# A change to a kernel

A Trainium2 kernel in raw Bass. Each change is traced through the code before it is run; then its result is given, and at the end why.

## The inputs

From the reference program:

~~~python
D_MODEL = 1024
BATCH = 1
SEQ = 512
DEPTH = 2
DEC_BATCH = 8
DEC_SEQ = 4
PAST_LEN = 2048
PAGE_SIZE = 128
NSA_HEADS = 8
NSA_KV_HEADS = 2
NSA_GROUP = NSA_HEADS // NSA_KV_HEADS
NSA_HD = 64
CMP_LEN = 32
CMP_STRIDE = 16
CMP_HIDDEN = 128
SEL_LEN = 64
N_SEL = 8
WINDOW = 512
Q_BLOCK = 128
ROPE_DIMS = NSA_HD // 4
ROPE_THETA = 500000.0
ML_HEADS = 4
ML_HD = 128
ML_W = ML_HEADS * ML_HD
ML_CHUNK = 64
CONV_W = 4
XA_HEADS = 4
XA_HD = 64
N_MEM = 256
D_FF = 4 * D_MODEL
EPS = 1e-6
NSA_Q_W = NSA_HEADS * NSA_HD
NSA_KV_W = 6 * NSA_KV_HEADS * NSA_HD
NSA_G_W = 3 * NSA_HEADS
COL_SPLITS = (NSA_Q_W, NSA_KV_W, NSA_G_W, 2 * ML_W, ML_W, ML_W, 2 * ML_HEADS)
IN_W = sum(COL_SPLITS)
MIX_W = NSA_Q_W + ML_W
kernel_name = 'nsa_mlstm_hymba_decode_step'
~~~

The reference program's inputs, by name, type and shape:

~~~text
x_prompt: float32 [1, 512, 1024]
x_sample: float32 [8, 4, 1024]
mem_prompt: float32 [1, 256, 1024]
cache_nsa_kv: float32 [160, 128, 2, 4, 2, 64]
cache_win_kv: float32 [2, 8, 512, 2, 2, 64]
cache_mem_kv: float32 [2, 8, 256, 2, 4, 64]
state_mlstm_C: float32 [2, 8, 4, 128, 128]
state_mlstm_n: float32 [2, 8, 4, 128]
state_mlstm_m: float32 [2, 8, 4]
state_conv: float32 [2, 8, 3, 1024]
page_table: int32 [8, 16]
norm_mix_g: float32 [2, 1024]
w_in: float32 [2, 1024, 3360]
nsa_qn_g: float32 [2, 64]
nsa_kn_g: float32 [2, 3, 64]
cmp_pos: float32 [2, 2, 32, 64]
cmp_w1: float32 [2, 2, 2048, 128]
cmp_w2: float32 [2, 2, 128, 64]
ml_conv_w: float32 [2, 4, 1024]
ml_conv_b: float32 [2, 1024]
ml_gate_b: float32 [2, 8]
ml_hn_g: float32 [2, 128]
w_out: float32 [2, 1024, 1024]
norm_xa_g: float32 [2, 1024]
norm_mem_g: float32 [2, 1024]
xa_wq: float32 [2, 1024, 256]
xa_wkv: float32 [2, 1024, 512]
xa_qn_g: float32 [2, 64]
xa_kn_g: float32 [2, 64]
xa_wo: float32 [2, 256, 1024]
norm_mlp_g: float32 [2, 1024]
mlp_w1: float32 [2, 1024, 4096]
mlp_w2: float32 [2, 4096, 1024]
~~~

## The kernel

This version passes the check below. Parts that the changes do not touch are left out, as marked.

~~~python
from contextlib import ExitStack
import numpy as np
import concourse.bass as bass
from concourse import mybir
F32 = mybir.dt.float32
I32 = mybir.dt.int32
ALU = mybir.AluOpType
ACT = mybir.ActivationFunctionType
AX = mybir.AxisListType
P = 128
D = 1024
KT = D // P
SEQ, DB, DS = 512, 8, 4
NS = DB * DS
TP = SEQ // P
TT = TP + 1
TOK = SEQ + NS
# ... lines 18 to 21 left out
HEADS, G, HG, HD = 8, 2, 4, 64
# ... lines 23 to 37 left out
ZQ, ZK, ZV, ZO, ZG, ZI = 0, 512, 1280, 1280 + MH * MV, 1792 + MH * MV, 1816 + MH * MV
# ... lines 39 to 58 left out
CH_AT = {}
# ... lines 60 to 70 left out
SLOT_AT = {1: 0, 0: 4224, 2: 8320, 3: 12416}
RING_W = 16512
POS_AT = 4096
LAST_AT = 4608
# ... lines 75 to 78 left out
SLOT, ORDER = dict(RING), [n for n, _ in RING]
FIRST_LOADS, SECOND_LOADS = ORDER[:ORDER.index("w1_1")], ORDER[ORDER.index("w1_1"):]
def slot_users():
    before, last = {}, {}
    for n in ORDER:
        before[n] = last.get(SLOT[n])
# ... lines 85 to 90 left out
class Stage:
    def __init__(self):
        self.parts = {}
# ... lines 94 to 99 left out
def build(nc, din, dout, staged):
    before = slot_users()
    with ExitStack() as ctx:
# ... lines 103 to 130 left out
        ps = ctx.enter_context(nc.psum_tensor("ps", [P, 8, 512], F32))
# ... lines 132 to 136 left out
        ropf = arena[:, _o:_o + KT * TOK]
        qkf = arena[:, _o + KT * TOK:_o + 2 * KT * TOK]
# ... lines 139 to 142 left out
        ident = cs("id")
# ... lines 144 to 168 left out
        def slot(n):
            at = LAST_AT if n == f"u{DB - 1}" else SLOT_AT[SLOT[n]]
# ... lines 171 to 178 left out
        class Chain:
            def __init__(self, done):
                self.done, self.count = done, 0
            def __call__(self, eng):
                def link(ins):
                    self.count += 1
                    ins.then_inc(self.done, 1)
                    eng.wait_ge(self.done, self.count)
# ... lines 187 to 249 left out
        def fill_ring(sp, l, loads):
            for n in loads:
# ... lines 252 to 268 left out
                if n in CH_AT:
                    at, w = CH_AT[n]
# ... lines 271 to 294 left out
        def load_ahead(sp, l, n, arrives):
            w, at = CH_AT[n][1], {"in4": 0, "qk0": CH_AT["in4"][1]}[n]
# ... lines 297 to 341 left out
        def projection_stage(stage, units, needs, norm, padding, after):
# ... lines 343 to 345 left out
            nth, cnt, steps = [], {"a": 0, "d": 0}, []
# ... lines 347 to 406 left out
        class TileNorm:
            def __init__(self, name, order, banks, gain_ready=None):
                self.squares, self.root, self.rows_ok, self.turned, self.out_a, self.out_d = [sem(f"{name}_{n}") for n in
                    ("squares", "root", "rows_ready", "turned", "copied_a", "copied_d")]
                self.order, self.gain_ready = order, gain_ready
                self.half = [ps[:, b, :].rearrange("p (k t) -> p k t", k=4) for b in banks]
# ... lines 413 to 437 left out
            def copy_a(self, act, n):
                t = self.order[n]
                act.wait_ge(self.turned, 2 * n + 1)
                nc.scalar.copy(hT[:, 0:4, t * P:t * P + P], self.half[0]).then_inc(self.out_a, 1)
# ... lines 442 to 468 left out
        def head_squares(link, v, c, tiles, scratch):
# ... lines 470 to 472 left out
            at = c + h * tiles.start
# ... lines 474 to 650 left out
        class Compression:
            PARTS = 6
            def __init__(self):
                self.prod, self.even_out, self.sums_ok, self.odd_ok, self.even_ok, self.hid_ok = [sem(f"compress_{n}") for n in
                    ("products", "even_copied", "pairs_added", "odd_ready", "even_ready", "hidden_ready")]
                self.pr2, self.ev2, self.weights_ok = [sem(f"compress_{n}") for n in ("outputs", "evicted", "weights_added")]
                self.xhid_ok, self.xpr2, self.xev2 = [sem(f"pcmp_{n}") for n in ("hidden_ready", "outputs", "evicted")]
                self.w1 = slot("cmpw").rearrange("p (k h j n) -> p k h j n", k=2, h=2, j=8)
                self.wsum = ring[:, WSUM_AT:WSUM_AT + 2048].rearrange("p (k j n) -> p k j n", k=2, j=8)
                self.w2 = pr("w2").rearrange("p (k d) -> p k d", k=2)
                self.hid = hTf[:, 3584:3584 + 8 * NC_S].rearrange("p (k b g c) -> p k b g c", k=2, b=2, g=G)
                self.xhid = hTf[:, 4896:4896 + 4 * NC_P].rearrange("p (k g c) -> p k g c", k=2, g=G)
                self.even, self.odd = hTf[:, 4608:4896], ropf[:, 3784:4072]
                self.part = 0
                read_at.update({f"u{u}": (self.prod, 3 * u + 3) for u in range(DB)})
                read_at["cmpw"] = read_at["cst"] = (self.prod, 3 * DB)
            def span(self, u):
                at, main, n = {0: (0, 0, 33), 1: (POS_AT, 8, 33), 6: (0, 0, 36), 7: (LAST_AT, 0, 36)}.get(
                    u, (SLOT_AT[1 - u % 2], 0, 32))
                return at, main, n
            def pages(self, u, j, odd, main=False):
                at, skip, n = self.span(u)
                if main and u < 2:
                    at, n = at + 16 * skip, 32
# ... lines 675 to 736 left out
            def take_even(self, act, u):
# ... lines 738 to 741 left out
                nc.scalar.copy(self.even[:, 0:n], ps[:, 5, 0:n]).then_inc(self.even_out, 1)
# ... lines 743 to 761 left out
            def add_pairs(self, dve, u):
                at, skip, n = self.span(u)
                if u < 2:
                    at, n = at + 16 * skip, 32
# ... lines 766 to 770 left out
            def take_odd(self, dve, link, u):
# ... lines 772 to 779 left out
                if u < 2:
                    dve.wait_ge(self.odd_ok, u + 1)
                    at = (256, 1)[u]
# ... lines 783 to 814 left out
        def mlstm_gates(l):
# ... lines 816 to 862 left out
            def scan_rows(dve, link):
# ... lines 864 to 882 left out
                nc.vector.tensor_tensor(n4(av), m3.to_broadcast([MH, DB, DS]), s4(grow), ALU.subtract).then_inc(ex, 1)
# ... lines 884 to 900 left out
        def prompt_mlstm(l, comp):
            gb, s_ok, kt, num, c_ok, w_ok, e_ok, p_ok, kw_ok, h_ok, cc_ok = [sem(f"mlp_{n}") for n in
# ... lines 903 to 905 left out
            def Pb(h, st, a, b):
                o = 1280 * (h % 2) + PB_AT[st] - P * st
                return hTf[:, o + a:o + b]
# ... lines 909 to 964 left out
            def _(act):
                link = act_chain(act)
                def exponent(h, st):
                    act.wait_ge(w_ok, 5 * h + st + 1)
                    w = W(TP * h + st)[:, st * P:SEQ]
                    nc.scalar.activation(w, w, ACT.Exp, scale=-1.0).then_inc(e_ok, 1)
                def state_weights(h):
                    act.wait_ge(w_ok, 5 * h + 5)
                    nc.scalar.activation(wpcol[:, h, :], wpcol[:, h, :], ACT.Exp).then_inc(e_ok, 1)
# ... lines 974 to 1001 left out
            def _(dve):
# ... lines 1003 to 1009 left out
                def probabilities(h, st):
                    u = TP * h + st
                    dve.wait_ge(e_ok, 5 * h + st + 1)
# ... lines 1013 to 1029 left out
                for h in range(MH):
# ... lines 1031 to 1035 left out
                    dve.wait_ge(e_ok, 5 * h + 5)
# ... lines 1037 to 1071 left out
        def sample_mlstm(l, comp):
# ... lines 1073 to 1077 left out
            kw, pT, tmp, decB, qm = (ropf[0:NS, 2592:2720], ropf[0:NS, 2720:2752], ropf[0:NS, 2752:2881],
# ... lines 1079 to 1086 left out
            def _(pe):
                pe.wait_ge(n_ld, 16)
                v = z[0:NS, TP, :]
                for h in range(MH):
# ... lines 1091 to 1097 left out
                    nc.tensor.transpose(ps[0:NS, 1, 128:256], qkT[:, MH + h, SEQ:TOK], ident).then_inc(gb, 1)
# ... lines 1099 to 1146 left out
            def _(dve):
                link = dve_chain(dve)
                dve.wait_ge(n_ld, 16)
                for h in range(MH):
# ... lines 1151 to 1159 left out
                    nc.vector.tensor_tensor(
                        vm, z[0:NS, TP, ZV + MV * h:ZV + MV * h + MD].rearrange("p (o d) -> p o d", o=1)
                        .to_broadcast([NS, DB, MD]),
                        oh.rearrange("p (b o) -> p b o", o=1).to_broadcast([NS, DB, MD]), ALU.mult).then_inc(dv, 1)
                    dve.wait_ge(ia, h + 1)
                    link(nc.vector.tensor_scalar(tmp, inter, ascol[:, h:h + 1], None, ALU.mult))
                    nc.vector.tensor_tensor(tmp, chunk, tmp, ALU.add).then_inc(taken, 1)
# ... lines 1167 to 1209 left out
        def prep_stage(l):
            tp, ea, ed = sem("prep_turned"), sem("prep_copied_a"), sem("prep_copied_d")
            heads_of = lambda t: ps[:, 3 * (t % 2), :]
# ... lines 1213 to 1237 left out
            def _(act):
                link = act_chain(act)
                act.wait_ge(cst_st[0], 32)
                for t in range(TT):
# ... lines 1242 to 1247 left out
                    nc.scalar.copy(o, i).then_inc(ea, 1)
# ... lines 1249 to 1259 left out
        def tile_attention(stage, l, units, outs, between):
            s_ok, mx, e_ok, scaled, pt, ptc, o_ok, o_used = [sem(f"{stage}_{n}") for n in
                ("scores", "maxima", "exponentials", "probs_scaled", "probs_turned", "probs_copied", "outputs", "outputs_read")]
            Pb = lambda u: hTf[:, 512 * (u % 6):512 * (u % 6) + 512]
            PT = lambda u: hTf[:, 3072 + 512 * (u % 4):3584 + 512 * (u % 4)]
            st = lambda u, c: stat[:, 8 * (u % 8) + c:8 * (u % 8) + c + 1]
            N = len(units)
            block = new_stage()
            @block.tensor
            def _(pe):
                def scores(u):
                    q, k, n = units[u][0:3]
                    if u >= 3:
                        pe.wait_ge(e_ok, u - 2)
                    nc.tensor.matmul(ps[:, u % 3, 0:n], q, k, start=True, stop=True).then_inc(s_ok, 1)
                def turn(u):
                    n = units[u][2]
                    pe.wait_ge(scaled, u + 1)
# ... lines 1278 to 1281 left out
                    ins.then_inc(pt, 1)
                def values(u):
                    pe.wait_ge(ptc, u + 2)
                    pair = u // 2
                    if pair >= 2:
                        pe.wait_ge(o_used, pair - 1)
# ... lines 1288 to 1303 left out
            def _(act):
                def copied(u):
                    act.wait_ge(pt, u + 1)
# ... lines 1307 to 1309 left out
                    nc.scalar.copy(PT(u)[:, 0:n], ps[:, 3 + u % 2, 0:n]).then_inc(ptc, 1)
                for u in range(N + 8):
                    if u < N:
                        n = units[u][2]
                        act.wait_ge(mx, u + 1)
                        if u >= 6:
                            act.wait_ge(pt, u - 5)
                        nc.scalar.activation(Pb(u)[:, 0:n], ps[:, u % 3, 0:n], ACT.Exp, bias=st(u, 0),
                                             accum_out=st(u, 1)).then_inc(e_ok, 1)
# ... lines 1319 to 1322 left out
            def _(dve):
                link = dve_chain(dve)
                def scale(u):
                    n = units[u][2]
                    dve.wait_ge(e_ok, u + 1)
                    link(nc.vector.reciprocal(st(u, 2), st(u, 1)))
                    p = Pb(u)[:, 0:n]
                    nc.vector.tensor_scalar(p, p, st(u, 2), None, ALU.mult).then_inc(scaled, 1)
                def output(pair):
                    dve.wait_ge(o_ok, pair + 1)
                    nc.vector.tensor_copy(outs[pair], ps[:, 5 + pair % 2, 0:P]).then_inc(o_used, 1)
# ... lines 1334 to 1343 left out
        def prompt_attention(l, comp):
            s_ok, shifted, r_ok, e_ok, pt, ptc, o_ok, o_used = [sem(f"pc_{n}") for n in
# ... lines 1346 to 1349 left out
            zg = z[:, :, ZG:ZG + 24].rearrange("p t (h r) -> p t h r", r=3)
# ... lines 1351 to 1353 left out
            def _(pe):
                def scores(t):
                    if t:
                        pe.wait_ge(shifted, t)
                    for h in range(HEADS):
                        g, hg = h % G, h // G
# ... lines 1360 to 1363 left out
                def turn(t):
# ... lines 1365 to 1369 left out
                    ins.then_inc(pt, 1)
                def values(t):
                    pe.wait_ge(ptc, 2 * t + 2)
                    if t:
                        pe.wait_ge(o_used, t)
                    for h in range(HEADS):
                        g, hg = h % G, h // G
# ... lines 1377 to 1401 left out
            def _(act):
                def exponential(t):
                    act.wait_ge(shifted, t + 1)
                    nc.scalar.activation(E(t), E(t), ACT.Exp).then_inc(e_ok, 1)
                def copies(t):
                    act.wait_ge(pt, t + 1)
                    if t >= 2:
                        act.wait_ge(o_ok, t - 1)
                    for i in range(2):
                        nc.scalar.copy(eT(t)[:, 4 * i:4 * i + 4, :],
                                       ps[0:n, 1 + i, :].rearrange("p (h t) -> p h t", h=4)).then_inc(ptc, 1)
                def output(t):
                    act.wait_ge(o_ok, t + 1)
                    nc.scalar.copy(z[:, t, ZQ:ZQ + 512], ps[:, 3, :]).then_inc(o_used, 1)
# ... lines 1416 to 1434 left out
            def _(dve):
                link = dve_chain(dve)
                bc = lambda a: a.rearrange("p (h o) -> p h o", o=1).to_broadcast([P, HEADS, n])
                def shift(t):
                    e, top_ = E(t), stat[:, 32 * (t % 2):32 * (t % 2) + 8]
                    dve.wait_ge(s_ok, t + 1)
                    if t >= 2:
                        dve.wait_ge(pt, t - 1)
                    ma = cs("cma")[:, n * t:n * t + n].rearrange("p (o c) -> p o c", o=1).to_broadcast([P, HG, n])
                    for g in range(G):
                        src = scores_of(g).rearrange("p (h c) -> p h c", h=HG)
                        link(nc.vector.tensor_tensor(e[:, g:HEADS:G, :], src, ma, ALU.add))
                    link(nc.vector.tensor_reduce(top_, e, AX.X, ALU.max))
                    nc.vector.tensor_tensor(e, e, bc(top_), ALU.subtract).then_inc(shifted, 1)
                def gated_rows(t):
                    e, st = E(t), lambda i: stat[:, 32 * (t % 2) + 8 * i:32 * (t % 2) + 8 * i + 8]
                    mm = cs("cmm")[:, n * t:n * t + n].rearrange("p (o c) -> p o c", o=1).to_broadcast([P, HEADS, n])
                    dve.wait_ge(e_ok, t + 1)
# ... lines 1453 to 1455 left out
                    link(nc.vector.reciprocal(st(2), st(1)))
                    link(nc.vector.tensor_tensor(st(3), st(2), zg[:, t, :, 0], ALU.mult))
                    nc.vector.tensor_tensor(e, e, bc(st(3)), ALU.mult).then_inc(r_ok, 1)
                def head_rows(first, last):
                    for t, h in [(t, h) for t in range(TT) for h in range(MH)][first:last]:
# ... lines 1461 to 1469 left out
                comp.finish_even(dve, DB - 2)
                comp.take_prompt_keys(dve)
                shift(0)
                comp.add_pairs(dve, DB - 1)
                shift(1)
                gated_rows(0)
                comp.take_odd(dve, link, DB - 1)
                comp.evict(dve, DB - 2)
                gated_rows(1)
                shift(2)
                comp.finish_even(dve, DB - 1)
                gated_rows(2)
                shift(3)
                comp.take_prompt_values(dve)
                gated_rows(3)
                comp.evict(dve, DB - 1)
        s_sel, s_win, s_cmp = qkf[:, 0:PAST + NS], qkf[:, 2080:2080 + WIN + NS], qkf[:, 2624:2752]
        imp, rep, top, impc = qkf[:, 2752:2785], qkf[:, 2786:2819], qkf[:, 2820:2828], qkf[:, 2828:2956]
        oT = qkf[:, 3000:3384].rearrange("p (r h t) -> p r h t", r=3, h=HG)
        qblk = qkf[:, 3400:3656].rearrange("p (b r) -> p b r", b=DB)
        pT = hTf[:, 0:23 * P].rearrange("p (i r) -> p i r", i=23)
        class Samples:
# ... lines 1492 to 1498 stand in the diff
                self.use, self.reader, count = {}, [], {"a": 0, "d": 0}
                def add(name, reader):
                    self.use[name] = len(self.reader)
                    count[reader] += 1
                    self.reader.append((reader, count[reader]))
                for p in range(steps):
                    for hb in range(2):
# ... lines 1506 to 1513 stand in the diff
                    read_at[f"win{hb}"] = (self.wr, self.use[hb, 5] + 1)
                self.keyT = [gain[:, P * i:P * i + P] for i in range(7)]
                self.keyT += [z[:, i // 4, ZV + P * (i % 4):ZV + P * (i % 4) + P] for i in range(16)]
                self.orow = qkf[:, 3656:3656 + 3 * P]
                self.rows = [slice(32 * b4, 32 * b4 + 32) for b4 in range(4)]
            def bank(self, hb, k):
                return ps[:, 6 + self.use[hb, k] % 2, :]
            def st(self, hb, c, w=1):
                return stat[:, 40 + 20 * hb + c:40 + 20 * hb + c + w]
            def was_read(self, eng, hb, k):
                r, n = self.reader[self.use[hb, k]]
                eng.wait_ge(self.rd[r], n)
            def bank_free(self, pe, hb, k):
                if self.use[hb, k] >= 2:
                    r, n = self.reader[self.use[hb, k] - 2]
                    pe.wait_ge(self.rd[r], n)
            def written(self, eng, hb, k):
                eng.wait_ge(self.wr, self.use[hb, k] + 1)
            def new_scores(self, pe, hb):
                pe.wait_ge(self.q_ok, 1)
                self.bank_free(pe, hb, 0)
                o = self.bank(hb, 0)
# ... lines 1536 to 1541 left out
                ins.then_inc(self.wr, 1)
            def window_scores(self, pe, hb):
                arrived(pe, f"win{hb}")
                self.bank_free(pe, hb, 1)
# ... lines 1546 to 1548 left out
                ins.then_inc(self.wr, 1)
            def importance(self, pe, hb):
                pe.wait_ge(self.pc_ok, hb + 1)
                self.bank_free(pe, hb, 2)
                nc.tensor.matmul(self.bank(hb, 2)[:, 0:NC_S], cs("grp"), s_cmp[:, 0:NC_S], start=True,
                                 stop=True).then_inc(self.wr, 1)
            def turn(self, pe, hb, k, tiles):
                self.bank_free(pe, hb, k)
                pe.wait_ge(self.ex, 3 * hb + (2 if k < 10 else 3))
                for i, (src, n) in enumerate(tiles):
                    ins = nc.tensor.transpose(self.bank(hb, k)[0:n, P * i:P * i + P], src, ident)
                ins.then_inc(self.wr, 1)
# ... lines 1561 to 1567 left out
            def cmp_window_values(self, pe, hb):
                self.bank_free(pe, hb, 5)
                self.was_read(pe, hb, 3)
                self.was_read(pe, hb, 4)
# ... lines 1572 to 1584 left out
                ins.then_inc(self.wr, 1)
            def key_scores(self, pe, hb, c):
# ... lines 1587 to 1589 left out
                self.bank_free(pe, hb, 6 + c)
# ... lines 1591 to 1594 left out
                ins.then_inc(self.wr, 1)
            def selected_values(self, pe, hb):
                self.bank_free(pe, hb, 15)
                for k in (12, 13, 14):
                    self.was_read(pe, hb, k)
# ... lines 1600 to 1611 left out
                ins.then_inc(self.wr, 1)
            def turn_outputs(self, pe, hb):
# ... lines 1614 to 1617 left out
                ins.then_inc(self.wr, 1)
# ... lines 1619 to 1622 left out
            def copy_cmp_window(self, act, link, hb):
                self.written(act, hb, 3)
                link(nc.scalar.copy(self.keyT[0][0:NC_S, :], self.bank(hb, 3)[0:NC_S, 0:P]))
                nc.scalar.copy(gain[:, P:4 * P], self.bank(hb, 3)[:, P:4 * P]).then_inc(self.rd["a"], 1)
            def copy_window_end(self, dve, link, hb):
                self.written(dve, hb, 4)
                link(nc.vector.tensor_copy(self.keyT[4], self.bank(hb, 4)[:, 0:P]))
                nc.vector.tensor_copy(self.keyT[5][0:NS, :], self.bank(hb, 4)[0:NS, P:2 * P]).then_inc(self.rd["d"], 1)
            def copy_selected(self, eng, hb, i):
                self.written(eng, hb, 10 + i)
                src = self.bank(hb, 10 + i)
                if i == 4:
                    nc.vector.tensor_copy(self.keyT[6][0:NS, :], src[0:NS, 0:P]).then_inc(self.rd["d"], 1)
                elif i % 2 == 0:
                    nc.scalar.copy(z[:, i, ZV:ZV + 512], src).then_inc(self.rd["a"], 1)
                else:
                    nc.vector.tensor_copy(z[:, i, ZV:ZV + 512], src).then_inc(self.rd["d"], 1)
            def queries(self, dve, link):
                link(nc.vector.memset(qblk, 0.0))
                for g in range(G):
                    for hg in range(HG):
                        p = slice(64 * g, 64 * g + 64)
                        c = 16 * g + 4 * hg
                        link(nc.vector.tensor_copy(qblk[p, :, c:c + 4],
                                                   qT[p, hg, SEQ:TOK].rearrange("p (b t) -> p b t", b=DB)))
                nc.vector.memset(impc[:, 127:128], 0.0).then_inc(self.q_ok, 1)
            def take_new_scores(self, dve, link, hb):
                src, new = self.bank(hb, 0), cs("new")[:, 32 * hb:32 * hb + 32]
                self.written(dve, hb, 0)
# ... lines 1652 to 1654 left out
                nc.vector.tensor_tensor(s_sel[:, PAST:], src[:, 160:192], new, ALU.add).then_inc(self.rd["d"], 1)
            def cmp_probabilities(self, dve, link, hb):
                dve.wait_ge(self.ex, 3 * hb + 1)
                link(nc.vector.reciprocal(self.st(hb, 2), self.st(hb, 1)))
                nc.vector.tensor_scalar(s_cmp[:, 0:NC_S], s_cmp[:, 0:NC_S], self.st(hb, 2), None,
                                        ALU.mult).then_inc(self.pc_ok, 1)
            def take_window_scores(self, dve, link, hb):
                src = self.bank(hb, 1)
                self.written(dve, hb, 1)
                link(nc.vector.tensor_copy(s_win[:, 4:WIN], src[:, 4:WIN]))
                nc.vector.tensor_tensor(s_win[:, 0:4], src[:, 0:4], cs("low"), ALU.add).then_inc(self.rd["d"], 1)
                self.was_read(dve, hb, 1)
                nc.vector.tensor_reduce(self.st(hb, 4), s_win, AX.X, ALU.max, negate=True).then_inc(self.mx, 1)
            def select_blocks(self, dve, link, hb):
                self.written(dve, hb, 2)
                nc.vector.tensor_copy(impc[:, 0:NC_S], self.bank(hb, 2)[:, 0:NC_S]).then_inc(self.rd["d"], 1)
                self.was_read(dve, hb, 2)
# ... lines 1672 to 1680 left out
            def take_cmp_window_outputs(self, dve, link, hb):
                self.written(dve, hb, 5)
                dve.wait_ge(self.ex, 3 * hb + 2)
                link(nc.vector.reciprocal(self.st(hb, 6), self.st(hb, 5)))
                link(nc.vector.tensor_copy(self.orow[:, 0:P], self.bank(hb, 5)[:, 0:P]))
                nc.vector.tensor_scalar(self.orow[:, P:2 * P], self.bank(hb, 5)[:, P:2 * P], self.st(hb, 6), None,
                                        ALU.mult).then_inc(self.rd["d"], 1)
            def take_key_scores(self, dve, link, hb, c):
                self.written(dve, hb, 6 + c)
                quarter = s_sel[:, c * 512:c * 512 + 512]
                per_block = rep[:, 8 * c:8 * c + 8].rearrange("p (s i) -> p s i", i=1).to_broadcast([P, 8, SELB])
                nc.vector.tensor_tensor(quarter.rearrange("p (s i) -> p s i", s=8),
                                        self.bank(hb, 6 + c).rearrange("p (s i) -> p s i", s=8), per_block,
                                        ALU.add).then_inc(self.rd["d"], 1)
                self.was_read(dve, hb, 6 + c)
# ... lines 1696 to 1699 left out
            def take_selected_outputs(self, dve, link, hb):
                self.written(dve, hb, 15)
                dve.wait_ge(self.ex, 3 * hb + 3)
                link(nc.vector.reciprocal(self.st(hb, 10), self.st(hb, 9)))
                nc.vector.tensor_scalar(self.orow[:, 2 * P:3 * P], self.bank(hb, 15)[:, 0:P], self.st(hb, 10), None,
                                        ALU.mult).then_inc(self.rd["d"], 1)
            def take_turned_outputs(self, dve, link, hb):
                self.written(dve, hb, 16)
                for r, at in enumerate((0, 256, 128)):
                    for g in range(G):
                        p = slice(64 * g, 64 * g + 64)
                        src = self.bank(hb, 16)[p, at:at + P].rearrange("p (b g h t) -> p g h b t", b=4, g=G, h=HG)[:, g]
                        ins = nc.vector.tensor_copy(
                            oT[p, r, :, 16 * hb:16 * hb + 16].rearrange("p h (b t) -> p h b t", b=4), src)
                        ins.then_inc(self.rd["d"], 1) if (r, g) == (2, G - 1) else link(ins)
        def attention(l):
            s_ok, mx, e_ok, f_ok, pt, ptc, v_ok, o_used = [sem(f"att_{n}") for n in
                ("scores", "maxima", "exponentials", "factors", "probs_turned", "probs_copied", "values", "outputs_read")]
            N = TP * HG * 2
            n_of = lambda p: (TP - p // (2 * HG)) * P
            heads_of = lambda p: (TP - 1 - p // (2 * HG), p // 2 % HG, p % 2)
            halves = lambda p: 1 if n_of(p) <= 256 else 2
            turns = lambda p: sum(halves(i) for i in range(p))
            S = lambda p: ps[:, 2 * (p % 2):2 * (p % 2) + 2, :]
            PTB, OB = ps[:, 4, :], ps[:, 5, :]
            Pb = lambda p, g: hTf[:, 1024 * (p % 3) + 512 * g:1024 * (p % 3) + 512 * g + n_of(p)]
            PT = lambda p: hTf[:, 3072 + 1024 * (p % 2):3072 + 1024 * (p % 2) + 2 * n_of(p)]
# ... lines 1727 to 1738 stand in the diff
                def scores(p):
                    t, hg, r = heads_of(p)
                    kT = (kselT, kwinT)[r]
                    if p >= 2:
                        pe.wait_ge(e_ok, 2 * p - 2)
                    for g in range(G):
                        nc.tensor.matmul(S(p)[:, g, 0:n_of(p)], qT[64 * g:64 * g + 64, hg, t * P:t * P + P],
# ... lines 1746 to 1759 stand in the diff
                    pe.wait_ge(ptc, turns(p + 1))
                    if r == 0 and p:
                        pe.wait_ge(o_used, p // 2)
# ... lines 1763 to 1781 stand in the diff
                    if 2 <= p < N + 2:
                        turn(p - 2, 0)
                    for hb in range(2):
                        s, late = p - FIRST[hb], LATE[hb]
                        if s == 0:
                            samples.new_scores(pe, hb)
                        if s == 1:
                            samples.window_scores(pe, hb)
                        if s == 2:
                            samples.importance(pe, hb)
                        if s == 3:
                            samples.turn_cmp_window(pe, hb)
                        if s == 4:
                            samples.turn_window_end(pe, hb)
                        if s == 5:
                            samples.cmp_window_values(pe, hb)
                        for c in range(4):
                            if s == late + 6 + c // 2:
                                samples.key_scores(pe, hb, c)
                        for i in range(5):
                            if s == late + 9 + i // 2:
                                samples.turn_selected(pe, hb, i)
                        if s == late + 12:
                            samples.selected_values(pe, hb)
                        if s == late + 13:
# ... lines 1807 to 1814 stand in the diff
            def _(act):
                link = act_chain(act)
                def exponential(p, g):
                    act.wait_ge(mx, p + 1)
                    if p >= 3:
                        act.wait_ge(pt, turns(p - 2))
                    nc.scalar.activation(Pb(p, g), S(p)[:, g, 0:n_of(p)], ACT.Exp, bias=top(p, g),
                                         accum_out=total(p, g)).then_inc(e_ok, 1)
                def copied(p, part):
                    n = n_of(p)
                    if p >= 2:
                        act.wait_ge(v_ok, p - 1)
                    act.wait_ge(pt, turns(p) + part + 1)
                    if halves(p) == 1:
                        nc.scalar.copy(PT(p), PTB[:, 0:2 * n]).then_inc(ptc, 1)
                    else:
                        nc.scalar.copy(PT(p)[:, n * part:n * part + n], PTB[:, 0:n]).then_inc(ptc, 1)
                for p in range(STEPS):
                    if 2 <= p < N + 2:
                        copied(p - 2, 0)
                    if p < N:
                        exponential(p, 0)
                    if 2 <= p < N + 2 and halves(p - 2) == 2:
                        copied(p - 2, 1)
                    if p < N:
                        exponential(p, 1)
                    for hb in range(2):
                        s, late = p - FIRST[hb], LATE[hb]
                        if s == 0:
                            samples.exponentials(act, hb, 0)
                        if s == 1:
                            samples.exponentials(act, hb, 1)
                        if s == 3:
                            samples.copy_cmp_window(act, link, hb)
                        if s == late + 8:
                            samples.exponentials(act, hb, 2)
# ... lines 1851 to 1862 stand in the diff
            def _(dve):
                link = dve_chain(dve)
                def maxima(p):
                    n = n_of(p)
                    dve.wait_ge(s_ok, 2 * p + 2)
# ... lines 1868 to 1890 stand in the diff
                    if p == 0:
# ... lines 1892 to 1899 stand in the diff
                            samples.take_new_scores(dve, link, hb)
                        if s == 1:
                            samples.cmp_probabilities(dve, link, hb)
                            samples.take_window_scores(dve, link, hb)
                        if s == 2:
                            samples.select_blocks(dve, link, hb)
                        if s == 4:
                            samples.copy_window_end(dve, link, hb)
                        if s == 5:
                            samples.take_cmp_window_outputs(dve, link, hb)
                        for c in range(4):
                            if s == late + 6 + c // 2:
                                samples.take_key_scores(dve, link, hb, c)
                        for i in (1, 3, 4):
                            if s == late + 9 + i // 2:
                                samples.copy_selected(dve, hb, i)
                        if s == late + 12:
                            samples.take_selected_outputs(dve, link, hb)
                        if s == late + 13:
                            samples.take_turned_outputs(dve, link, hb)
        A = lambda a, n: arena[:, a:a + n]
        memx = A(TT * ZW, 2048).rearrange("p (t w) -> p t w", t=MT)
        zm = A(512, 1024).rearrange("p (t w) -> p t w", t=MT)
        kmT = A(ZW + 512, 512).rearrange("p (e m) -> p e m", e=2)
        memT = [A((2 + t) * ZW + 512, D).rearrange("p (k m) -> p k m", k=KT) for t in range(MT)]
        msq = qkf[:, 0:D]
# ... lines 1926 to 1937 left out
        def head_factors(link, view, g, c):
            t, h, w = view.shape[1], view.shape[2], view.shape[3]
            link(nc.vector.reciprocal(stat[:, 80 + c:80 + c + t * h], stat[:, 80 + c:80 + c + t * h]))
            r = stat[:, 80 + c:80 + c + t * h].rearrange("p (t h o) -> p t h o", t=t, o=1)
            link(nc.vector.tensor_tensor(view, view, r.to_broadcast([P, t, h, w]), ALU.mult))
            gg = g.rearrange("p (a b w) -> p a b w", a=1, b=1).to_broadcast([P, t, h, w])
# ... lines 1944 to 1946 left out
        def cross_attention(l):
# ... lines 1948 to 1954 left out
            def pe_between(pe, u):
                for hb in range(2):
# ... lines 1957 to 1968 left out
                    if s == 3:
                        pe.wait_ge(pn, hb + 1)
                        for i in range(2):
                            ins = nc.tensor.transpose(bank[:, i * P:i * P + P], sx[:, i * P:i * P + P], ident)
# ... lines 1973 to 2030 left out
        def mlp_hidden(l, arena_stored, norm):
# ... lines 2032 to 2053 left out
            def bank(s, m):
                return ps[:, (7 * s + IN_ORDER.index(m)) % 8, 0:W2]
# ... lines 2056 to 2083 left out
            def _(act):
                arena_stored(act)
                link = act_chain(act)
                def copy_first(s):
                    act.wait_ge(m_ok[1], s + 1)
                    nc.scalar.copy(C(s, 1, 1), bank(s, 1)).then_inc(c1, 1)
                def copy_fifth(s):
                    act.wait_ge(m_ok[5], s + 1)
                    nc.scalar.copy(C(s, 2, 2), bank(s, 5)).then_inc(c5, 1)
# ... lines 2093 to 2157 left out
        def mlp_out(l, used):
# ... lines 2159 to 2236 left out
            def _(act):
# ... lines 2238 to 2241 left out
                for h in range(2):
# ... lines 2243 to 2247 left out
                    nc.scalar.copy(U, both(1)).then_inc(freed[1], 1)
# ... lines 2249 to 2252 left out
                    nc.scalar.copy(V5, both(5)).then_inc(freed[5], 1)
# ... lines 2254 to 2262 left out
            def _(dve):
# ... lines 2264 to 2279 left out
                def add_half(h):
# ... lines 2281 to 2285 left out
                    samples = sum_groups(x[0:NS, TP, 512 * h:512 * h + 512], 512, onto=True)
                    if h:
                        dve.wait_ge(smp, 2)
                        samples(link, nc.vector, ps[:, 7, :]).then_inc(tiles_out, 1)
# ... lines 2290 to 2320 left out
                    samples(link, nc.vector, ps[:, 7, :]).then_inc(smp_out, 1)
# ... lines 2322 to 2373 left out
        def output_projection(l, norm, used):
# ... lines 2375 to 2471 left out
            def _(act):
# ... lines 2473 to 2487 left out
                for t in range(MT):
                    act.wait_ge(tp, t + 1)
                    nc.scalar.copy(memT[t][:, 0:4, :], turned(t, 0)).then_inc(ea, 1)
                load_gain(act, l, 1)
                for t in range(MT):
                    act.wait_ge(kv, t + 1)
                    nc.scalar.copy(zm[:, t, :], ps[:, 6 + t, :]).then_inc(kv_ok, 1)
# ... lines 2495 to 2509 left out
            def _(dve):
# ... lines 2511 to 2518 left out
                zg = z[0:NS, TP, ZG:ZG + 24].rearrange("p (h r) -> p h r", r=3)
                out = z[0:NS, TP, ZQ:ZQ + 512].rearrange("p (h d) -> p h d", h=HEADS)
                tmp = qkf[0:NS, 1024:1536].rearrange("p (h d) -> p h d", h=HEADS)
                for r in range(3):
# ... lines 2523 to 2525 left out
                    nc.vector.tensor_tensor(tmp if r else out, src, gt, ALU.mult).then_inc(own_done, 1)
# ... lines 2527 to 2529 left out
                nc.vector.tensor_tensor(out, out, tmp, ALU.add).then_inc(own_done, 1)
# ... lines 2531 to 2557 left out
        def cross_queries(l, norm):
# ... lines 2559 to 2593 left out
            def _(act):
                def copy(i):
                    act.wait_ge(prod, i + 1)
                    act.wait_ge(ev, i)
                    nc.scalar.copy(zx[:, order[i], :], bank(i)).then_inc(ev, 1)
# ... lines 2599 to 2612 left out
            def _(dve):
# ... lines 2614 to 2618 left out
                def factors(i):
                    dve.wait_ge(root, i + 1)
                    head_factors(link, heads(order[i]), pr("xq"), 40 + XH * order[i]).then_inc(q_ok, 1)
# ... lines 2622 to 2735 left out
        _, first_norm = new_group()
        with nc.Fori(0, DEPTH) as l:
# ... lines 2738 to 2747 left out
            held, first = new_group()
# ... lines 2749 to 2907 left out
~~~

## The check

Each version is built for the chip and then run in the instruction-level simulator with its race detector on. The run must end, and the outputs must be finite and agree with the reference within bounds. A version can fail by a data race, a semaphore race, a deadlock, NaN or inf, wrong values, a read of memory that it has not written, or a refusal by the build. The simulator fills memory that was never written with NaN and refuses most reads of bytes that still belong to an earlier tile. The race detector takes semaphore waits and drains, with what follows from them, as order. Queue order serves between TensorE's matmuls and transposes, except in the row-tile case below; on another engine it does not order a compute instruction's write after an earlier compute instruction's read, whatever the distance. It also counts as data races, when nothing orders them, two engines on one PSUM bank and 32-partition quadrant, reads included; two matmuls from different row tiles of one tiling mode into one bank and quadrant; and two Pool instructions in which different Q7 cores both read or both write the same 16 partitions, the cores being counted from each operand's start partition. A wait on an engine's compute instruction covers its earlier compute instructions. Most reads of SBUF or PSUM bytes last written under another tensor's name are refused, padding included.

## Change 1, to the kernel above

~~~diff
--- before.py
+++ after.py
@@ -1492,7 +1492,7 @@
             USES = {0: (0,), 1: (1,), 2: (2,), 3: (3,), 4: (4,), 5: (5,)}
             LATE_USES = {6: (6, 7), 7: (8, 9), 9: (10, 11), 10: (12, 13), 11: (14,), 12: (15,), 13: (16,)}
             READ_BY_ACT = (3, 10, 12)
-            def __init__(self, steps, first, late, spread_at):
+            def __init__(self, steps, first, late):
                 self.q_ok, self.wr, self.pc_ok, self.mx, self.ex = [sem(f"samp_{n}") for n in
                     ("queries", "bank_written", "cmp_probs", "maxima", "exponentials")]
                 self.rd = {"a": sem("samp_bank_read_a"), "d": sem("samp_bank_read_d")}
@@ -1506,8 +1506,6 @@
                         s = p - first[hb]
                         for k in self.USES.get(s, ()) + self.LATE_USES.get(s - late[hb], ()):
                             add((hb, k), "a" if k in self.READ_BY_ACT else "d")
-                    if p in spread_at:
-                        add(("spread", spread_at[p]), "a")
                 for hb in range(2):
                     read_at.update({f"k{2 * hb + i}": (self.wr, self.use[hb, 9] + 1) for i in range(2)})
                     read_at.update({f"v{2 * hb + i}": (self.wr, self.use[hb, 15] + 1) for i in range(2)})
@@ -1727,12 +1725,11 @@
             top = lambda p, g, w=1: stat[:, 2 * (p % 2) + g:2 * (p % 2) + g + w]
             total = lambda p, g, w=1: stat[:, 8 + 2 * (p % 4) + g:8 + 2 * (p % 4) + g + w]
             factor = lambda p, g, w=1: stat[:, 16 + 2 * (p % 4) + g:16 + 2 * (p % 4) + g + w]
-            spread = lambda q: ropf[:, 3784 + 256 * (q % 2):4040 + 256 * (q % 2)]
-            tmp = qkf[:, 4040:4296]
+            scaled = lambda p, g: ropf[:, 3784 + 256 * (p % 2) + P * g:3784 + 256 * (p % 2) + P * g + P]
             zg = z[:, :, ZG:ZG + 24].rearrange("p t (h r) -> p t h r", r=3)
             causal2 = cs("causal").rearrange("p (o c) -> p o c", o=1).to_broadcast([P, 2, P])
             STEPS, FIRST, LATE = N + 4, (1, 18), (0, 2)
-            samples = Samples(STEPS, FIRST, LATE, {p: (p - 3) // 2 for p in range(3, N + 3, 2)})
+            samples = Samples(STEPS, FIRST, LATE)
             block = new_stage()
             @block.tensor
             def _(pe):
@@ -1746,14 +1743,14 @@
                                          kT[64 * g:64 * g + 64, 0:n_of(p)], start=True, stop=True).then_inc(s_ok, 1)
                 def turn(p, part):
                     n = n_of(p)
-                    pe.wait_ge(e_ok, 2 * p + 2)
+                    pe.wait_ge(f_ok, 2 * p + 2)
                     if p or part:
                         pe.wait_ge(ptc, turns(p) + part)
                     for g in range(G):
                         if halves(p) == 1 or g == part:
                             for i in range(n // P):
                                 at = (g * n if halves(p) == 1 else 0) + P * i
-                                ins = nc.tensor.transpose(PTB[:, at:at + P], Pb(p, g)[:, P * i:P * i + P], ident)
+                                ins = nc.tensor.matmul(PTB[:, at:at + P], Pb(p, g)[:, P * i:P * i + P], scaled(p, g), start=True, stop=True)
                     ins.then_inc(pt, 1)
                 def values(p):
                     t, hg, r = heads_of(p)
@@ -1763,19 +1760,10 @@
                     for i in range(t + 1):
                         for g in range(G):
                             vc = ZK + 256 * (r + 1) + 128 + 64 * g
-                            ins = nc.tensor.matmul(OB[64 * g:64 * g + 64, P * r:P * r + P], z[:, i, vc:vc + 64],
+                            ins = nc.tensor.matmul(OB[64 * g:64 * g + 64, 0:P], z[:, i, vc:vc + 64],
                                                    PT(p)[:, g * n_of(p) + P * i:g * n_of(p) + P * i + P],
-                                                   start=(i == 0), stop=(i == t))
+                                                   start=(i == 0 and r == 0), stop=(i == t and r == 1))
                     ins.then_inc(v_ok, 1)
-                def spread_factors(q):
-                    pe.wait_ge(f_ok, q + 1)
-                    samples.bank_free(pe, "spread", q)
-                    o = samples.bank("spread", q)
-                    for r in range(2):
-                        for g in range(G):
-                            ins = nc.tensor.matmul(o[64 * g:64 * g + 64, P * r:P * r + P],
-                                                   factor(2 * q + r, g).to_broadcast([P, 64]), ident, start=True, stop=True)
-                    ins.then_inc(samples.wr, 1)
                 for p in range(STEPS):
                     if p < N:
                         scores(p)
@@ -1807,8 +1795,6 @@
                             samples.turn_outputs(pe, hb)
                     if 2 <= p < N + 2 and halves(p - 2) == 2:
                         turn(p - 2, 1)
-                    if 3 <= p < N + 3 and p % 2:
-                        spread_factors((p - 3) // 2)
                     if 3 <= p < N + 3:
                         values(p - 3)
             @block.scalar
@@ -1851,12 +1837,6 @@
                         for i in (0, 2):
                             if s == late + 9 + i // 2:
                                 samples.copy_selected(act, hb, i)
-                    if 3 <= p < N + 3 and p % 2:
-                        q = (p - 3) // 2
-                        samples.written(act, "spread", q)
-                        if q >= 2:
-                            act.wait_ge(o_used, q - 1)
-                        nc.scalar.copy(spread(q), samples.bank("spread", q)[:, 0:256]).then_inc(samples.rd["a"], 1)
                     if p == FIRST[0] + 14:
                         load_window(act, l, "win1")
             @block.vector
@@ -1868,23 +1848,20 @@
                     d = S(p)[:, :, n - P:n]
                     link(nc.vector.tensor_tensor(d, d, causal2, ALU.add))
                     nc.vector.tensor_reduce(top(p, 0, 2), S(p)[:, :, 0:n], AX.X, ALU.max, negate=True).then_inc(mx, 1)
-                def factors(q):
-                    t, hg, _ = heads_of(2 * q)
-                    dve.wait_ge(e_ok, 4 * q + 4)
-                    f = factor(2 * q, 0, 4)
-                    link(nc.vector.reciprocal(f, total(2 * q, 0, 4)))
-                    f = f.rearrange("p (r g) -> p r g", r=2)
-                    gates = zg[:, t, G * hg:G * hg + G, 1:3].rearrange("p g r -> p r g")
-                    nc.vector.tensor_tensor(f, f, gates, ALU.mult).then_inc(f_ok, 1)
+                def factors(p):
+                    t, hg, r = heads_of(p)
+                    dve.wait_ge(e_ok, 2 * p + 2)
+                    if p >= 2:
+                        dve.wait_ge(pt, turns(p - 1))
+                    link(nc.vector.reciprocal(factor(p, 0, 2), total(p, 0, 2)))
+                    for g in range(G):
+                        nc.vector.tensor_scalar(scaled(p, g), ident, factor(p, g), zg[:, t, G * hg + g, 1 + r:2 + r],
+                                                ALU.mult, ALU.mult).then_inc(f_ok, 1)
                 def output(q):
                     t, hg, _ = heads_of(2 * q)
                     dve.wait_ge(v_ok, 2 * q + 2)
-                    samples.was_read(dve, "spread", q)
-                    nc.vector.tensor_tensor(tmp, OB[:, 0:256], spread(q), ALU.mult).then_inc(o_used, 1)
-                    dve.wait_ge(o_used, q + 1)
                     out = z[:, t, ZQ + P * hg:ZQ + P * hg + P]
-                    link(nc.vector.tensor_tensor(out, tmp[:, 0:P], out, ALU.add))
-                    link(nc.vector.tensor_tensor(out, tmp[:, P:2 * P], out, ALU.add))
+                    nc.vector.tensor_tensor(out, OB[:, 0:P], out, ALU.add).then_inc(o_used, 1)
                 for p in range(STEPS + 1):
                     if p < N:
                         maxima(p)
@@ -1892,8 +1869,8 @@
                         samples.queries(dve, link)
                     if p >= 5 and p % 2:
                         output((p - 5) // 2)
-                    if 2 <= p < N + 2 and p % 2 == 0:
-                        factors((p - 2) // 2)
+                    if 1 <= p < N + 1:
+                        factors(p - 1)
                     for hb in range(2):
                         s, late = p - FIRST[hb], LATE[hb]
                         if s == 0:
~~~

### Trace

1. Hunks in order.
 - `Samples.__init__` loses `spread_at`, and the loop loses the `("spread", q)` uses. Banks 6/7 and the `wr`/`rd` counts are renumbered.
 - `spread` (ropf 3784:4296) and `tmp` (qkf 4040:4296) go. `scaled(p, g)` takes ropf 3784+256(p%2)+128g, 128 wide.
 - `turn` waits on `f_ok` instead of `e_ok`, and multiplies by `scaled` instead of transposing. It writes PTB, bank 4.
 - `values` puts both r into OB columns 0:128, bank 5, with one accumulation across r.
 - `spread_factors` and the ACT spread copy go, with their waits.
 - `factors` runs per p with a new `pt` wait and two `f_ok` increments. `output` becomes one add. The loop calls `factors(p - 1)` for 1 <= p < N+1.

2. Renumbered banks. Each remaining use gives one `wr` increment on PE and one `rd["a"]` or `rd["d"]` increment. Are the orders the same on both sides? FIRST = (1, 18) and LATE = (0, 2). hb 0 runs from p=1 to p=14 (s=13), and hb 1 from p=18 to p=33 (s=15), so they never interleave.
 - hb 0 takes uses 0 to 16 and hb 1 takes 17 to 33, and PE issues them in that order.
 - ACT reads k = 3, 10, 12 and DVE the rest in increasing k; `copy_selected` for i in (1, 3, 4) gives 11, 13, 14. The counts agree.
 - No iteration has more than two uses, so `bank_free` always names a reader from an earlier iteration. Use 18 (hb 1, k=1) waits for use 16, the turned outputs of hb 0.
 - `read_at` entries are formed from the new `use` values, so they follow the numbering.

3. Shape and meaning of the new product. `nc.tensor.matmul(PTB[:, at:at + P], Pb(p, g)[...], scaled(p, g), start=True, stop=True)` computes lhsT.T @ rhs. The result is out[key, q] = Pb[q, key] · scaled[q, q], the transposed probabilities times the query's factor. `scaled` is `ident` times `factor(p, g)` times the gate, diagonal. Sizes are 128x128 by 128x128, output fp32 in bank 4, at most 512 columns. Each `start=True` clears written-bits over the bank, but nothing accumulates there, and the Trainium skill's PSUM page says data stays. Legal and correct.

4. Gate index. The old code used `zg[:, t, G*hg:G*hg+G, 1:3]` ordered r, g; the new scalar is `zg[:, t, G * hg + g, 1 + r:2 + r]`, a [P, 1] column. For p=5, `heads_of` gives t=3, hg=2, r=1, hence heads 4+g, gate 2. This agrees. Both pointer scalars are fp32 in SBUF and share a dtype, as the skill's VectorE page requires. The argument order matches the other `tensor_scalar` calls, with a second scalar and op.

5. RAW on `scaled`, `factor` and `Pb`. The reciprocal is linked, so DVE waits on it before `tensor_scalar` reads `factor`. `f_ok` gains two per p; `turn(p)` waits `2 * p + 2`: p=0 wants 2, p=31 wants 64. The loop makes factors 0 to 31, so 64 arrives. Does dropping `e_ok` expose Pb? `factors(p)` waits `e_ok` 2p+2 before its `f_ok`, so both exponentials precede the turn transitively.

6. WAR on `scaled`. `factors(p)` overwrites the buffer of p-2 after `pt >= turns(p - 1)`, the sum of halves 0..p-2, reached only when every part of `turn(p-2)` is done. At p=2 the count is turns(1)=2 (n_of(0)=512, two halves). p=0 and p=1 use separate halves.

7. WAR on the stat columns. `factor` repeats every 4 p. For p=4, the reciprocal overwrites what `tensor_scalar` of p=0 read on the same DVE queue, and queue order would not do. But `pt >= turns(3)` means turn(2) ran, which waited `f_ok` 6, so scale instructions 0 to 2 completed. `total` also repeats every 4: `exponential(p)` waits `mx` p+1, and DVE issues `maxima(p)` after `factors(p-2)` and its link wait, so the read of p-4 is finished.

8. OB accumulation. For q=0: values(0) starts with i=0, r=0 for g=0 (partitions 0-63) and g=1 (64-127). The zero regions are distinct quadrant pairs, so neither start clears the other. values(1) has `start` false everywhere, and bits set by values(0) make it add. Do other matmuls reset bank 5 in between? Scores write banks 0-3, turns bank 4, samples 6 and 7. The scales differ per r but are already in PT, so the sum is right without per-r columns.

9. OB reuse. values(2q) waits `o_used` p//2 = q; `output(q)` increments once, after `v_ok` 2q+2. Middle trip q=7: values(14) waits 7, that is, output(6) done; output(7) waits v_ok 16. `nc.vector.tensor_tensor(out, OB[:, 0:P], out, ALU.add)` has one PSUM input, allowed. Outputs run at odd p from 5 to 35, q 0 to 15.

10. The last `output` no longer waits on itself. Is the end of the stage then unordered? The stage builder is left out. In `prompt_attention`, ACT's last `output(t)` also writes z columns with only `o_used`; such order is likely left to the stage change. Not a fault that the printed lines show.

11. Removed waits. ACT lost its spread and `o_used` waits; they guarded `spread` only. `copied` still waits `v_ok` p-1 for PT and `pt` for PTB; `exponential` still waits `pt` for Pb. DVE lost `was_read("spread")`, which guarded its own operand. PE lost `f_ok` in `spread_factors`, now in `turn`.

12. Deadlock. PE trip p needs factors(p-2), in DVE trip p-1 before that trip's samples. DVE trip p-1 needs `e_ok` from ACT trip p-2, `pt` of turn(p-4) from PE trip p-2, scores(p-1) of PE trip p-1, and values of trip p-2. ACT trip p-2 needs turn(p-4,1) of PE trip p-2 and maxima(p-2) of DVE. Every edge goes to an earlier trip or an earlier place in the trip.
 - First trips: DVE p=1 runs maxima(1), needing scores(1), which waits for nothing from DVE; then factors(0) needs `e_ok` 2, which ACT trip 0 gives. PE p=2 turns with `f_ok` 2.
 - Last: DVE p=32 runs factors(31), `pt` wait turns(30), PE trip 31. turn(31) is PE trip 33. No cycle.

13. Memory of `scaled`. The range ropf 3784:4296 equals the old `spread` range inside 8·544 = 4352 columns. DVE writes it from trip 1 where ACT wrote from trip 3. `self.odd` at 3784:4072 belongs to the earlier compression stage. Every column of a `scaled` block is written, zeros included, before PE reads it.

14. Weighing. No place fails on the printed lines. The riskiest new access is DVE rewriting `scaled` while PE may still read it, closed by `dve.wait_ge(pt, turns(p - 1))`; next is the accumulation held open over two `values` calls, closed by `if r == 0 and p: pe.wait_ge(o_used, p // 2)` and the single start. What remains open is the hidden stage boundary and any hidden early reader of that ropf range. The forecast is a pass.

Verdict before the run: it passes the check (chance of passing: 87 in 100).

### Result

The version passed the check. It also gave the right result on a Trainium2 chip.

## Why change 1 passed

A near version failed with a data race:

~~~text
PsumBankConflict: PSUM bank conflict (core 0): DVE READ(ps) and the earlier PE WRITE(ps) both use PSUM bank 5, partitions 0-31, and nothing orders them: the earlier instruction is PE instruction #1020 and engine DVE is only synchronized with PE instructions through #1005.
Prior Instruction I-2955 :  PE Matmult out=[dt.float32@ps_set+2688:[[4096, 64], [1, 128]]] in=[dt.float32@hT_set+3328:[[5120, 128], [1, 128]], dt.float32@arena_set+5576:[[20404, 128], [1, 64]]] start_tensor_calc=False stop_tensor_calc=False tile_size=(128, 64) tile_position=(0, 0) 
[cut]
~~~

From that version to this one:

~~~diff
--- before.py
+++ after.py
@@ -1727,5 +1727,4 @@
             factor = lambda p, g, w=1: stat[:, 16 + 2 * (p % 4) + g:16 + 2 * (p % 4) + g + w]
             scaled = lambda p, g: ropf[:, 3784 + 256 * (p % 2) + P * g:3784 + 256 * (p % 2) + P * g + P]
-            OQ = lambda q: OB[:, P * (q % 2):P * (q % 2) + P]
             zg = z[:, :, ZG:ZG + 24].rearrange("p t (h r) -> p t h r", r=3)
             causal2 = cs("causal").rearrange("p (o c) -> p o c", o=1).to_broadcast([P, 2, P])
@@ -1757,10 +1756,10 @@
                     t, hg, r = heads_of(p)
                     pe.wait_ge(ptc, turns(p + 1))
-                    if r == 0 and p >= 4:
-                        pe.wait_ge(o_used, p // 2 - 1)
+                    if r == 0 and p:
+                        pe.wait_ge(o_used, p // 2)
                     for i in range(t + 1):
                         for g in range(G):
                             vc = ZK + 256 * (r + 1) + 128 + 64 * g
-                            ins = nc.tensor.matmul(OQ(p // 2)[64 * g:64 * g + 64, :], z[:, i, vc:vc + 64],
+                            ins = nc.tensor.matmul(OB[64 * g:64 * g + 64, 0:P], z[:, i, vc:vc + 64],
                                                    PT(p)[:, g * n_of(p) + P * i:g * n_of(p) + P * i + P],
                                                    start=(i == 0 and r == 0), stop=(i == t and r == 1))
@@ -1863,5 +1862,5 @@
                     dve.wait_ge(v_ok, 2 * q + 2)
                     out = z[:, t, ZQ + P * hg:ZQ + P * hg + P]
-                    nc.vector.tensor_tensor(out, OQ(q), out, ALU.add).then_inc(o_used, 1)
+                    nc.vector.tensor_tensor(out, OB[:, 0:P], out, ALU.add).then_inc(o_used, 1)
                 for p in range(STEPS + 1):
                     if p < N:
@@ -1869,8 +1868,8 @@
                     if p == 0:
                         samples.queries(dve, link)
+                    if p >= 5 and p % 2:
+                        output((p - 5) // 2)
                     if 1 <= p < N + 1:
                         factors(p - 1)
-                    if p >= 5 and p % 2:
-                        output((p - 5) // 2)
                     for hb in range(2):
                         s, late = p - FIRST[hb], LATE[hb]
~~~

The place most likely to break is bank 5. `values` now accumulates both r into `OB[64 * g:64 * g + 64, 0:P]`, and DVE reads it in `output(q)`. What keeps PE out during that read is `if r == 0 and p:` with `pe.wait_ge(o_used, p // 2)`: values(2q) starts only after output(q-1) has finished. `dve.wait_ge(v_ok, 2 * q + 2)` holds the other side.

The near version alternated `OQ` halves and waited only `p // 2 - 1`, from p = 4. So values(2q) could write while output(q-1) still read the other 128 columns.

Its message fits. `ps_set+2688` is 5·512 + 128, the odd-q half. `hT_set+3328` is 3072 + 256, so p is even, g = 0, i = 2, and start is false. Those fit p = 2, 6, 10 or 14; the DVE reader is not named, and is likely output(q-1) at columns 0:128.

The rule is the PSUM skill page's: two engines in one bank and 32-partition quadrant collide even at disjoint columns. The message applies the same rule. Splitting a bank by columns therefore gives no double buffer.

The trace in hindsight. The forecast was right. Step 9 decided it: `values(2q) waits o_used p//2 = q`, recounted at q = 7 as values(14) waiting for 7 outputs, 0 to 6. Every step tested holds up.

Step 12's list leaves out some edges, such as `turn`'s and `values`' waits on `ptc`. Some of them stay within a trip, such as this one: PE trip 2q+3 waits for output(q-1) in DVE trip 2q+3. There only maxima(2q+3) stands before it, and that needs scores issued first in the same PE trip, so no cycle forms.

Step 10 rested on left-out lines, the stage boundary, as did the doubt over a hidden reader of ropf 3784:4296. The passing run settles both for the simulator, and the separate chip run gave the right result.

To carry over. When a PSUM accumulator is reused between TensorE and another engine, check that the wait before the next group covers the reader of the whole bank and quadrant, since disjoint columns do not separate them.
